# A change to a kernel

A Trainium2 kernel in Tile. Each change is traced through the code before it is run; then its result is given, and at the end why.

## The reference

~~~python
import math
import jax, jax.numpy as jnp
from jax import lax
import numpy as np
D_MODEL = 1024
BATCH = 1
SEQ = 1024
DEPTH = 1
D_BRANCH = D_MODEL
N_BRANCH = 3
CONV_K = 31
HGRN_HEAD = 128
HGRN_HEADS = D_BRANCH // HGRN_HEAD
HGRN_CHUNK = 64
FOX_HEAD = 64
FOX_HEADS = D_BRANCH // FOX_HEAD
Q_BLOCK = 128
EPS = 1e-6
SPLIT_SIZES = (D_BRANCH, D_BRANCH, D_BRANCH,
               D_BRANCH, D_BRANCH, D_BRANCH, D_BRANCH,
               D_BRANCH, D_BRANCH, D_BRANCH, D_BRANCH, FOX_HEADS,
               N_BRANCH * D_MODEL)
N_IN = sum(SPLIT_SIZES)
kernel_name = 'hybrid_conv_hgrn2_fox_gated'
def rms_norm(x, g):
    xf = x.astype(jnp.float32)
    y = xf * lax.rsqrt(jnp.mean(xf * xf, axis=-1, keepdims=True) + EPS)
    return (y * g.astype(jnp.float32)).astype(x.dtype)
def layer_norm(x, g, b):
    xf = x.astype(jnp.float32)
    mu = jnp.mean(xf, axis=-1, keepdims=True)
    var = jnp.mean(jnp.square(xf - mu), axis=-1, keepdims=True)
    y = (xf - mu) * lax.rsqrt(var + EPS)
    return (y * g.astype(jnp.float32) + b.astype(jnp.float32)).astype(x.dtype)
def conformer_conv(val, glu_gate, conv_w, conv_b, ln_g, ln_b):
    u = val * jax.nn.sigmoid(glu_gate)
    y = lax.conv_general_dilated(
        u, conv_w[:, None, :].astype(u.dtype), window_strides=(1,),
        padding=[(CONV_K - 1, 0)],
        dimension_numbers=('NWC', 'WIO', 'NWC'),
        feature_group_count=D_BRANCH) + conv_b
    return jax.nn.silu(layer_norm(y, ln_g, ln_b))
def hgrn2(q, f_pre, i, lb, norm_g):
    B, S, _ = q.shape
    H, Dh, C = HGRN_HEADS, HGRN_HEAD, HGRN_CHUNK
    nc = S // C
    f32 = jnp.float32
    qf = jax.nn.silu(q.astype(f32))
    z = f_pre.astype(f32)
    lbf = lb.astype(f32)
    f = lbf + (1.0 - lbf) * jax.nn.sigmoid(z)
    k = 1.0 - f
    log_f = jnp.logaddexp(jnp.log(lbf), jnp.log1p(-lbf) + jax.nn.log_sigmoid(z))
    v = i.astype(f32)
    def to_chunks(t):
        return t.reshape(B, nc, C, H, Dh).transpose(1, 0, 3, 2, 4)
    causal = jnp.tril(jnp.ones((C, C), dtype=bool))
    def step(state, xs):
        qc, kc, vc, gc = xs
        b = jnp.cumsum(gc, axis=2)
        diff = b[:, :, :, None, :] - b[:, :, None, :, :]
        decay = jnp.exp(jnp.where(causal[:, :, None], diff, -jnp.inf))
        scores = jnp.einsum('bhtd,bhsd,bhtsd->bhts', qc, kc, decay)
        o = (jnp.einsum('bhts,bhsv->bhtv', scores, vc)
             + jnp.einsum('bhtd,bhdv->bhtv', qc * jnp.exp(b), state))
        b_last = b[:, :, -1:, :]
        new_state = (jnp.exp(b_last[:, :, 0, :])[..., None] * state
                     + jnp.einsum('bhsd,bhsv->bhdv', kc * jnp.exp(b_last - b), vc))
        return new_state, o
    s0 = jnp.zeros((B, H, Dh, Dh), f32)
    _, o = lax.scan(step, s0, (to_chunks(qf), to_chunks(k), to_chunks(v), to_chunks(log_f)))
    o = o.transpose(1, 0, 3, 2, 4).reshape(B, S, H, Dh)
    o = o * lax.rsqrt(jnp.mean(o * o, axis=-1, keepdims=True) + EPS)
    o = o * norm_g.astype(f32).reshape(H, Dh)
    return o.reshape(B, S, D_BRANCH).astype(q.dtype)
def forgetting_attention(q, k, v, f_logit, qn_g, kn_g):
    B, S, _ = q.shape
    H, Dh = FOX_HEADS, FOX_HEAD
    f32 = jnp.float32
    qh = rms_norm(q.reshape(B, S, H, Dh), qn_g).transpose(0, 2, 1, 3)
    kh = rms_norm(k.reshape(B, S, H, Dh), kn_g).transpose(0, 2, 1, 3)
    vh = v.reshape(B, S, H, Dh).transpose(0, 2, 1, 3)
    F = jnp.cumsum(jax.nn.log_sigmoid(f_logit.astype(f32)), axis=1).transpose(0, 2, 1)
    nb = S // Q_BLOCK
    q_blocks = qh.reshape(B, H, nb, Q_BLOCK, Dh).transpose(2, 0, 1, 3, 4)
    F_blocks = F.reshape(B, H, nb, Q_BLOCK).transpose(2, 0, 1, 3)
    key_pos = jnp.arange(S)
    scale = 1.0 / math.sqrt(Dh)
    def block(args):
        qb, Fb, blk = args
        logits = jnp.einsum('bhqd,bhkd->bhqk', qb, kh).astype(f32) * scale
        logits = logits + Fb[..., None] - F[:, :, None, :]
        q_pos = blk * Q_BLOCK + jnp.arange(Q_BLOCK)
        logits = jnp.where(key_pos[None, :] <= q_pos[:, None], logits, -jnp.inf)
        p = jax.nn.softmax(logits, axis=-1).astype(vh.dtype)
        return jnp.einsum('bhqk,bhkd->bhqd', p, vh)
    out = lax.map(block, (q_blocks, F_blocks, jnp.arange(nb)))
    return out.transpose(1, 0, 3, 2, 4).reshape(B, S, D_BRANCH)
def setup_inputs(seed: int = 0) -> dict:
    key = jax.random.key(seed)
    ks = jax.random.split(key, 15)
    nrm = jax.random.normal
    return {
        'x': nrm(ks[0], (BATCH, SEQ, D_MODEL), jnp.float32),
        'norm_g': 1.0 + 0.02 * nrm(ks[1], (DEPTH, D_MODEL), jnp.float32),
        'w_in': nrm(ks[2], (DEPTH, D_MODEL, N_IN), jnp.float32) * D_MODEL ** -0.5,
        'conv_w': nrm(ks[3], (DEPTH, CONV_K, D_BRANCH), jnp.float32) * CONV_K ** -0.5,
        'conv_b': 0.02 * nrm(ks[4], (DEPTH, D_BRANCH), jnp.float32),
        'conv_ln_g': 1.0 + 0.02 * nrm(ks[5], (DEPTH, D_BRANCH), jnp.float32),
        'conv_ln_b': 0.02 * nrm(ks[6], (DEPTH, D_BRANCH), jnp.float32),
        'hgrn_lb_logits': 0.5 * nrm(ks[7], (DEPTH, D_BRANCH), jnp.float32),
        'hgrn_norm_g': 1.0 + 0.02 * nrm(ks[8], (DEPTH, D_BRANCH), jnp.float32),
        'fox_f_bias': 2.0 + 0.1 * nrm(ks[9], (DEPTH, FOX_HEADS), jnp.float32),
        'fox_qn_g': 1.0 + 0.02 * nrm(ks[10], (DEPTH, FOX_HEAD), jnp.float32),
        'fox_kn_g': 1.0 + 0.02 * nrm(ks[11], (DEPTH, FOX_HEAD), jnp.float32),
        'w_branch': nrm(ks[12], (DEPTH, N_BRANCH, D_BRANCH, D_MODEL), jnp.float32) * D_BRANCH ** -0.5,
        'w_out': nrm(ks[13], (DEPTH, D_MODEL, D_MODEL), jnp.float32) * (0.5 * D_MODEL ** -0.5),
    }
def reference(x, norm_g, w_in, conv_w, conv_b, conv_ln_g, conv_ln_b, hgrn_lb_logits,
              hgrn_norm_g, fox_f_bias, fox_qn_g, fox_kn_g, w_branch, w_out):
    B, S, _ = x.shape
    split_points = np.cumsum(SPLIT_SIZES)[:-1].tolist()
    p = jax.nn.softmax(hgrn_lb_logits.astype(jnp.float32), axis=0)
    cum = jnp.cumsum(p, axis=0)
    lower_bounds = cum - cum[0:1]
    for l in range(DEPTH):
        h = rms_norm(x, norm_g[l])
        proj = jnp.einsum('bsd,dn->bsn', h, w_in[l])
        (a_val, a_glu, a_gate, b_q, b_f, b_i, b_gate,
         c_q, c_k, c_v, c_gate, c_f, merge) = jnp.split(proj, split_points, axis=-1)
        ya = conformer_conv(a_val, a_glu, conv_w[l], conv_b[l], conv_ln_g[l], conv_ln_b[l]) * jax.nn.silu(a_gate)
        yb = hgrn2(b_q, b_f, b_i, lower_bounds[l], hgrn_norm_g[l]) * jax.nn.silu(b_gate)
        yc = forgetting_attention(c_q, c_k, c_v, c_f + fox_f_bias[l], fox_qn_g[l], fox_kn_g[l]) * jax.nn.silu(c_gate)
        branches = jnp.stack([ya, yb, yc], axis=2)
        branch_d = jnp.einsum('bskc,kcd->bskd', branches, w_branch[l])
        gates = jax.nn.sigmoid(merge.reshape(B, S, N_BRANCH, D_MODEL))
        mixed = jnp.sum(gates * branch_d, axis=2)
        x = x + jnp.einsum('bsd,de->bse', mixed, w_out[l])
    return x
_drawn_inputs = setup_inputs
def setup_inputs(seed=0):
    import zlib
    import numpy as np
    out = dict(_drawn_inputs(seed))
    spreads = {}
    factors = {'norm_g': 8.0,
     'conv_b': 32.439,
     'conv_ln_g': 48.739,
     'conv_ln_b': 48.325,
     'hgrn_norm_g': 37.629,
     'fox_f_bias': 8.0,
     'fox_qn_g': 8.0,
     'fox_kn_g': 8.0}
    for name, (base, spread) in spreads.items():
        noise = np.random.default_rng([zlib.crc32(name.encode()), seed]).standard_normal(out[name].shape)
        drawn = base * np.exp(spread * noise) if base else spread * noise
        out[name] = __import__('jax').numpy.asarray(drawn.astype(out[name].dtype))
    for name, factor in factors.items():
        out[name] = (out[name] * factor).astype(out[name].dtype)
    return out
~~~

## The kernel

This version passes the check below. Parts that the changes do not touch are left out, as marked.

~~~python
from contextlib import ExitStack
import concourse.bass as bass
import concourse.bass_isa as bass_isa
import concourse.tile as tile
from concourse import mybir
from concourse.masks import make_identity
F32 = mybir.dt.float32
F32R = mybir.dt.float32r
UI32 = mybir.dt.uint32
AF = mybir.ActivationFunctionType
ALU = mybir.AluOpType
PSUM = bass.MemoryType.PSUM
DRAM = bass.MemoryType.DRAM
AX = mybir.AxisListType.X
RMAX = bass_isa.ReduceOp.max
RADD = bass_isa.ReduceOp.add
P = 128
S = 1024
H2 = 512
KT = 8
EPS = 1e-6
NEG = -1e30
FW = 1056
NF1 = 10
NF2 = 8
RES = 5
HP = 300
NLB = 3
OGY = 3500.0
OGZ = 500.0
HGY = 300.0
ATY = 2500.0
OC = 1
OW = S - OC * P
OAT = 4
AHC = 3
ORD = "a0b1c"
AHB = 2
MASKNS = 400.0
ATTLAG = 0.0
NWARM = 16
class Free:
    def __init__(self):
        self.late, self.early, self.slot = [], [], {}
        self.count = 0
    def add(self, pool, n, name, early):
        (self.early if early else self.late).extend((pool, f"{name}{i}", early) for i in range(n))
    def n(self, late=False):
        return len(self.late) + (0 if late else len(self.early))
    def get(self, late=False, dt=F32):
        s = self.early.pop(0) if self.early and not late else self.late.pop(0)
        self.count += 1
        t = s[0].tile([P, FW], dt, name=f"{s[1]}_{self.count}", tag=s[1], bufs=1)
        self.slot[id(t)] = (s, t)
        return t
    def put(self, *ts):
        for t in ts:
            s = self.slot.pop(id(t))[0]
            (self.early if s[2] else self.late).append(s)
class Co:
    def __init__(self, gen, name):
        self.gen, self.name = gen, name
        self.last = 0.0
        self.ready = 0.0
        self.cond = None
        self.dve = False
class Sched:
    MARGIN = 1700.0
    def __init__(self, nc):
        self.nc = nc
        self.t = {"pe": 0.0, "act": 0.0, "dve": 0.0, "pool": 0.0}
        self.cos = []
        self.cur = None
        self.lin = None
        self.table = "-"
    def use(self, e, ns):
        c = self.cur
        s = max(self.t[e], c.last)
        self.t[e] = c.last = s + ns
    def mm(self, out, lhsT, rhs, start, stop, ns):
        if self.cur is self.lin:
            self.t["pe"] += ns
            self.cur.last = self.t["pe"]
        else:
            self.use("pe", ns)
        self.nc.tensor.matmul(out, lhsT=lhsT, rhs=rhs, start=start, stop=stop)
    def tr(self, out, in_, ident):
        self.use("pe", 110)
        self.nc.tensor.transpose(out, in_, ident)
    def act(self, out, in_, func, **kw):
        ns = 0.833 * in_.free_size() + 100 + 93 * (len(kw) > 0)
        want = {AF.Exp: "e", AF.Ln: "l", AF.Sigmoid: "s", AF.Tanh: "es"}.get(func)
        if want is not None and self.table not in want:
            self.table = want[0]
            ns += 1283
        self.use("act", ns)
        return self.nc.scalar.activation(out, in_, func, **kw)
    def tt(self, out, a, b, op):
        self.use("dve", 1.04 * out.free_size() + 65)
        self.nc.vector.tensor_tensor(out=out, in0=a, in1=b, op=op)
    def stt(self, out, a, s, b, op0, op1):
        self.use("dve", 1.04 * out.free_size() + 65)
        self.nc.vector.scalar_tensor_tensor(out=out, in0=a, scalar=s, in1=b, op0=op0, op1=op1)
    def ts(self, out, a, s1, s2, op0, op1):
        self.use("dve", 0.6 * out.free_size() + 65)
        self.nc.vector.tensor_scalar(out=out, in0=a, scalar1=s1, scalar2=s2, op0=op0, op1=op1)
    def cp(self, out, in_):
        self.use("dve", 0.6 * out.free_size() + 65)
        self.nc.vector.tensor_copy(out, in_)
    def pred(self, out, mask, data):
        self.use("dve", 1.04 * out.free_size() + 90)
        self.nc.vector.copy_predicated(out, mask, data)
    def start(self, gen, name, dve=False):
        c = Co(gen, name)
        c.dve = dve
        c.last = c.ready = self.cur.last if self.cur is not None else 0.0
        self.cos.append(c)
        return c
# ... lines 119 to 161 left out
def build(tc, x, norm_g, w_in, conv_w, conv_b, ln_g, ln_b, hgrn_g, f_bias, qn_g, kn_g,
# ... lines 163 to 171 left out
    const = ctx.enter_context(tc.tile_pool(name="const", bufs=1))
    wpool = ctx.enter_context(tc.tile_pool(name="wpool", bufs=2))
    f1pool = ctx.enter_context(tc.tile_pool(name="f1", bufs=1))
    psum = ctx.enter_context(tc.tile_pool(name="psum", bufs=2, space=PSUM))
    dram = ctx.enter_context(tc.tile_pool(name="dram", bufs=1, space=DRAM))
    hctx = ExitStack()
    hpool = hctx.enter_context(tc.tile_pool(name="hpool", bufs=1, side="right"))
    p1ctx, yctx = ExitStack(), ExitStack()
    banks = [psum.tile([P, H2], F32, name=f"bank{i}", bufs=1) for i in range(8)]
    lbanks, xbanks = banks[:NLB], banks[NLB:]
    def ps_lin():
        lbanks.append(lbanks.pop(0))
        return lbanks[-1]
    def bget(n):
        if len(xbanks) < n:
            yield lambda: len(xbanks) >= n
        return [xbanks.pop(0) for _ in range(n)]
    def bput(*ts):
        xbanks.extend(ts)
    ident = const.tile([P, P], F32, name="ident")
    make_identity(nc, ident)
    eps_t = const.tile([P, 1], F32, name="eps_t")
    nc.vector.memset(eps_t, EPS)
    warm = const.tile([P, 1], F32, name="warm")
    nc.scalar.activation(warm, eps_t, AF.Sqrt)
    eps4_t = const.tile([P, 1], F32, name="eps4_t")
    nc.vector.memset(eps4_t, 4 * EPS)
    one_t = const.tile([P, 1], F32, name="one_t")
    nc.vector.memset(one_t, 1.0)
    ones_bd = const.tile([P, P], F32R, name="ones_bd")
# ... lines 202 to 204 left out
    lvl = {m: const.tile([P, 192], F32, name=f"lvl{m}") for m in (2, 8)}
    lvl1 = const.tile([P, 64], F32, name="lvl1")
    vecs = const.tile([P, KT, 35], F32, name="vecs")
    taps = const.tile([P, KT, 31], F32, name="taps")
    lnh = const.tile([P, KT, 2], F32, name="lnh")
    ghalf = const.tile([P, KT, 1], F32, name="ghalf")
    gq = const.tile([P, 1], F32, name="gq")
    gk = const.tile([P, 1], F32, name="gk")
    fb = const.tile([16, 1], F32, name="fb")
    negF = const.tile([P, KT, 16], F32, name="negF")
    rk = const.tile([P, 2, KT, 2], F32, name="rk")
    sm = const.tile([P, 168], F32, name="sm")
    ss = const.tile([P, KT, 4], F32, name="ss")
    dgs = [const.tile([P, P], F32, name=f"dg{i}") for i in range(2)]
    for m in (2, 8):
        g = P // (4 * m)
        nc.gpsimd.memset(lvl[m], 1.0)
        lv = lvl[m].rearrange("p (g c) -> p g c", g=g)
        off = 0
        for j in range(3):
            w = (3 - j) * m
            v = lv[:, :, off:off + w]
            nc.gpsimd.affine_select(out=v, in_=v, pattern=[[-4 * m, g], [0, w]],
                                    compare_op=ALU.is_ge, fill=0.0, base=-j * m,
                                    channel_multiplier=1)
            nc.gpsimd.affine_select(out=v, in_=v, pattern=[[4 * m, g], [0, w]],
                                    compare_op=ALU.is_ge, fill=0.0, base=(j + 1) * m - 1,
                                    channel_multiplier=-1)
            off += w
    nc.gpsimd.memset(lvl1, 1.0)
    nc.gpsimd.affine_select(out=lvl1, in_=lvl1, pattern=[[-2, 64]], compare_op=ALU.is_equal,
                            fill=0.0, base=0, channel_multiplier=1)
    F = Free()
    F.add(f1pool, NF1, "fa", False)
    f2pool = p1ctx.enter_context(tc.tile_pool(name="f2", bufs=1))
    F.add(f2pool, NF2, "fb", True)
    Qst = [f2pool.tile([P, S], F32R, name=f"qst{h}") for h in range(2)]
    Khi = [f2pool.tile([P, S], F32R, name=f"khi{h}") for h in range(2)]
    Klo = [f2pool.tile([P, S], F32R, name=f"klo{h}") for h in range(2)]
    Gt = [f2pool.tile([P, 2 * KT, 96], F32, name=f"gt{h}") for h in range(2)]
    nc.vector.memset(Klo[0][64:128].bitcast(F32), 0.0)
    nc.vector.memset(Klo[1][0:64].bitcast(F32), 0.0)
    ydram = {b: dram.tile([KT, P, S], F32, name=f"y{b}") for b in "bc"}
    zdram = dram.tile([KT, P, S], F32, name="zdram")
    mdram = dram.tile([KT, P, S], F32, name="mdram")
    def need(n, late=False):
        return lambda: F.n(late) >= n
    def fput(*ts):
        F.put(*ts)
    class Job:
        def __init__(self, src, X, done, pre=None, narrow=False):
            self.src, self.X, self.done, self.pre, self.narrow = src, X, done, pre, narrow
            self.raw = self.hi = self.lo = None
    def fetch(j):
        j.raw = wpool.tile([P, KT, P], F32, name="wraw", tag="wraw", bufs=2)
        nc.sync.dma_start(out=j.raw, in_=j.src.rearrange("(k p) c -> p k c", p=P))
    def split(j, eng=nc.vector, pin=lambda ins: ins):
        j.hi = wpool.tile([P, KT, P], F32R, name="whi", tag="whi", bufs=2)
        if j.narrow:
            pin(nc.scalar.activation(j.hi, j.raw, AF.Copy))
            pin(eng.tensor_tensor(out=j.hi[:, :, 32:48], in0=j.raw[:, :, 0:16],
                                  in1=j.hi[:, :, 0:16].bitcast(F32), op=ALU.subtract))
            return
        j.lo = wpool.tile([P, KT, P], F32R, name="wlo", tag="wlo", bufs=2)
        with tc.high_priority(0 if sc.lin is None else HP):
            pin(nc.scalar.activation(j.hi, j.raw, AF.Copy))
            pin(eng.tensor_tensor(out=j.lo, in0=j.raw, in1=j.hi.bitcast(F32), op=ALU.subtract))
        sc.t["act"] += 950
        sc.t["dve"] += 1130
    def lin(jobs, hooks):
        seq = [(0, 0), (1, 0), (0, 1), (1, 1)] + [(n, h) for n in range(2, len(jobs)) for h in (0, 1)]
        for m, (n, half) in enumerate(seq):
# ... lines 277 to 280 left out
            for i in {0: (), 3: (2,)}.get(m, (n + 1,) if n > 1 and not half else ()):
                if i < len(jobs):
                    split(jobs[i])
            if not half and j.pre is not None:
                yield from j.pre()
            X = j.X()
# ... lines 287 to 302 left out
    def halves(a):
        if F.n() < 1:
            yield need(1)
        t = F.get(dt=F32R)
        hi, lo = t[:, 0:H2], t[:, H2:S]
        sc.act(hi, a, AF.Copy)
        sc.tt(lo, a, hi.bitcast(F32), ALU.subtract)
        return t, hi, lo
    def new_pair(c):
        return {"c": c}
    busy = {"K": False, "Q": False, "G": False}
    NEWTON = (-0.0625, 0.1875)
# ... lines 315 to 336 left out
    def fgate2():
        yield
        b = fg["F"]
        pt, = yield from bget(1)
        for k in range(KT):
            sc.tr(pt[:, k * 16:(k + 1) * 16], b[0:16, k * P:(k + 1) * P], ident[0:16, 0:16])
        sc.act(negF, pt[:, 0:128].rearrange("p (k h) -> p k h", k=KT), AF.Copy, scale=-1.0)
        fput(b)
        bput(pt)
    def q_pre(st):
        def f():
            yield need(2 + RES)
            st["qg"], st["sq"] = F.get(), F.get()
        return f
    def q_done(st):
        def f(half, hs, ps):
            sc.act(st["qg"][:, hs], ps, AF.Identity, scale=gq)
            sc.act(st["sq"][:, hs], ps, AF.Square)
        return f
    def k_pre(st):
        def f():
            yield lambda: F.n() >= 2 + RES and not busy["K"]
            busy["K"] = True
            st["sk"], st["y0"] = F.get(), F.get()
        return f
    def k_done(st):
        def f(half, hs, ps):
            for h in range(2):
                a = slice(h * 64, h * 64 + 64)
                b = slice(64 - h * 64, 128 - h * 64)
                sc.act(Khi[h][a, hs], ps[a, :], AF.Copy, scale=gk[a])
                sc.act(Khi[h][b, hs], ps[a, :], AF.Copy, scale=gk[a])
                sc.stt(Klo[h][a, hs], ps[a, :], gk[a], Khi[h][a, hs].bitcast(F32),
                       ALU.mult, ALU.subtract)
            sc.act(st["sk"][:, hs], ps, AF.Copy)
            if half == 1:
                sc.start(qkprep(st), f"qk{st['c']}")
# ... lines 374 to 430 left out
    def v_pre(st):
        def f():
            yield need(2 + RES)
            st["vT"], st["V"] = F.get(), F.get()
        return f
    def v_done(st, tag, cb):
        def f(half, hs, ps):
            sc.act(st["vT"][:, hs], ps, AF.Copy)
            if half == 1:
                sc.start(vprep(st, tag, cb), f"v{tag}{st['c']}")
        return f
# ... lines 442 to 456 left out
    def g_pre(st):
        def f():
            yield need(2 + RES)
            st["gt"], st["th"] = F.get(), F.get()
        return f
    def g_done(st):
        def f(half, hs, ps):
            sc.act(st["th"][:, hs], ps, AF.Tanh, scale=0.5)
            sc.stt(st["gt"][:, hs], st["th"][:, hs], 1.0, ps, ALU.add, ALU.mult)
            if half == 1:
                fput(st.pop("th"))
                st["g"] = True
        return f
    def att(st):
# ... lines 471 to 476 left out
        for i in (3, 2, 1, 0):
            yield need(i + 2)
            T = [F.get() for _ in range(i + 1)]
            MB = F.get()
# ... lines 481 to 507 left out
    def soft(st, i, T, MB, blks):
        c = st["c"]
        M = MB[:, 0:H2].rearrange("p (h t) -> p h t", h=2)
        B = MB[:, H2:S].rearrange("p (h t) -> p h t", h=2)
        V = st["V"]
        def fold(op):
            if i:
                sc.tt(M, blks[0], blks[1], op)
            else:
                sc.cp(M, blks[0])
            for j in range(2 if i else 1, 2 * i + 2):
                v = M if j < 2 * i + 1 else M[:, :, P:256]
                sc.tt(v, v, blks[j], op)
        dg = T[i][:, 0:768].rearrange("p (h t) -> p h t", h=2)
        for a in (0, 256):
            v = dg[:, :, a:a + P]
            sc.use("pool", MASKNS)
            nc.gpsimd.affine_select(out=v, in_=v, pattern=[[0, 2], [1, P]], compare_op=ALU.is_ge,
                                    fill=NEG, base=0, channel_multiplier=-1)
        fold(ALU.max)
        sc.use("pool", 3600)
        nc.gpsimd.partition_all_reduce(MB[:, H2:S], MB[:, 0:H2], P, RMAX)
        yield 0
        for k in range(i):
# ... lines 532 to 540 left out
        sc.use("pool", 3600)
        nc.gpsimd.partition_all_reduce(MB[:, H2:S], MB[:, 0:H2], P, RADD)
        sc.cur.last = mark
        ts_ = slice(256 * i, 256 * i + 256)
# ... lines 545 to 561 left out
        if st["left"] == 0:
            L, O = st["L"][:, 0:S], st["O"][:, 0:S]
# ... lines 564 to 569 left out
    def bq_pre(st):
        def f():
            yield lambda: F.n() >= 1 + RES and not busy["G"]
            busy["G"] = True
            st["sg"] = F.get()
        return f
    def bq_done(st):
        def f(half, hs, ps):
            sg = st["sg"][:, hs]
            sc.act(sg, ps, AF.Tanh, scale=0.5)
            sc.stt(Gt[0][:, half * 8:half * 8 + 8, 0:64], sg.rearrange("p (c t) -> p c t", c=8),
                   1.0, ps.rearrange("p (c t) -> p c t", c=8), ALU.add, ALU.mult)
            if half == 1:
                fput(st.pop("sg"))
        return f
    def bf_pre(st):
        def f():
            yield need(2 + RES)
            st["f"], st["k0"] = F.get(), F.get()
        return f
    def bf_done(st):
        def f(half, hs, ps):
            sc.act(st["f"][:, hs], ps, AF.Sigmoid)
            sc.act(st["k0"][:, hs], ps, AF.Sigmoid, scale=-1.0)
        return f
    def hgrn(st):
# ... lines 596 to 604 left out
        Sv = Ss[:, 0:S].rearrange("p (c t) -> p c t", c=KT)
        sc.nc.gpsimd.memset(Ss[:, 0:S], 0.0)
        sc.tt(G0[:, :, 64:96], q0[:, :, :, 1], f4[:, :, :, 1], ALU.mult)
        qa2 = qa[:, 0:S].rearrange("p (c g e) -> p c g e", c=2 * KT, e=2)
# ... lines 609 to 618 left out
        def half_levels(cp, kk, G):
            ps, = yield from bget(1)
            pv = ps[:, 0:384].rearrange("p (c x) -> p c x", c=4)
            for q in range(4):
                for r in range(2):
                    e = 8 * cp + 2 * q + r
                    sc.mm(pv[r * 64:(r + 1) * 64, q, :], kk[:, e * 64:(e + 1) * 64], G[:, e, :],
                          True, True, 150)
            return ps, pv
# ... lines 628 to 640 left out
        for li, (m, Tm, Um, Tn) in enumerate(((2, T2, U2, T8), (8, T8, U8, T32),
                                              (32, T32, U32, T128))):
            n = S // m
            G = n // 4
# ... lines 645 to 756 left out
        sc.use("pool", 7200)
        nc.gpsimd.partition_all_reduce(Ss[:, 0:S], KN[:, 0:S], P, RADD)
        sc.act(KN[:, 0:S], Ss[:, 0:S], AF.Ln, scale=1.0 / P, bias=eps4_t)
        sc.act(KN[:, 0:S], KN[:, 0:S], AF.Exp, scale=-0.5)
# ... lines 761 to 766 left out
    def glu_pre(st):
        def f():
            yield need(2, True)
            st["th"], st["u"] = F.get(True), F.get(True)
            nc.gpsimd.memset(st["u"][:, 0:30], 0.0)
        return f
    def glu_done(st):
        def f(half, hs, ps):
            sc.act(st["th"][:, hs], ps, AF.Tanh, scale=0.5)
        return f
    def val_done(st):
        def f(half, hs, ps):
            sc.stt(st["u"][:, 30 + half * H2:30 + (half + 1) * H2], st["th"][:, hs], 1.0, ps,
                   ALU.add, ALU.mult)
            if half == 1:
                fput(st.pop("th"))
                sc.start(conv(st), f"conv{st['c']}", dve=True)
        return f
# ... lines 785 to 804 left out
    def lnstats():
        yield need(3)
        mean, ssq, zt = cv["sum"], F.get(), [F.get(), F.get()]
        sc.use("pool", 7200)
        nc.gpsimd.partition_all_reduce(ssq[:, 0:S], mean[:, 0:S], P, RADD)
        sc.act(mean[:, 0:S], ssq[:, 0:S], AF.Copy, scale=1.0 / 1024)
        for c in range(KT):
# ... lines 812 to 825 left out
        sc.use("pool", 7200)
        nc.gpsimd.partition_all_reduce(var, w, P, RADD)
        sc.act(w, var, AF.Ln, scale=1.0 / 1024, bias=eps_t)
        sc.act(rs, w, AF.Exp, scale=-0.5)
# ... lines 830 to 836 left out
    Y = {}
    def yload(b):
        yield lambda: "pool" in Y and Y["free"]
        Y["free"] = False
        for k in range(KT):
# ... lines 842 to 845 left out
            sc.use("pool", 2300)
            nc.gpsimd.tensor_tensor(out=Y["lo"][k], in0=t[:, 0:S], in1=Y["hi"][k].bitcast(F32),
                                    op=ALU.subtract)
            fput(t)
# ... lines 850 to 852 left out
    def merge_pre(b, j):
        def f():
            yield need(1, True)
            mg[b, j] = F.get(True)
        return f
    def merge_done(b, j):
        def f(half, hs, ps):
            sc.act(mg[b, j][:, hs], ps, AF.Tanh, scale=0.5)
        return f
    def br_pre(b, j):
        def f():
# ... lines 864 to 867 left out
            if b == "a":
                yield lambda: cv.get("ya") == KT
                if "mix" not in Y:
                    hctx.close()
                    mp = ctx.enter_context(tc.tile_pool(name="mix", bufs=1, side="right"))
                    Y["mix"] = [[mp.tile([P, S], F32R, name=f"mx{n}{k}") for k in range(KT)]
                                for n in ("hi", "lo")]
            else:
                yield lambda: Y.get(b)
        return f
    def br_done(b, j):
        def f(half, hs, ps):
            th = mg[b, j][:, hs]
            sc.stt(th, th, 1.0, ps, ALU.add, ALU.mult)
            if b != "c":
                sc.tt(th, th, mg[b, j, "old"][:, hs], ALU.add)
            if b == "a":
                mh, ml = Y["mix"][0][j][:, hs], Y["mix"][1][j][:, hs]
                sc.act(mh, th, AF.Copy, scale=0.5)
                sc.stt(ml, th, 0.5, mh.bitcast(F32), ALU.mult, ALU.subtract)
            else:
                nc.sync.dma_start(out=mdram[j, :, hs], in_=th)
            if half == 1:
                if b != "c":
                    fput(mg[b, j, "old"])
                fput(mg[b, j])
                if j == KT - 1:
                    Y["free"] = True
                    if b == "a":
                        Y["end"] = True
                elif b == "a" and j == OAT:
                    sc.start(oprep(), "oprep")
        return f
    def yX():
        return [Y["hi"], Y["lo"]]
    def ag_pre(st):
        def f():
            yield lambda: cv.get("done") and Y["free"] and F.n() >= 4
            st["gt"], st["th"], st["z"], st["w"] = (F.get() for _ in range(4))
            nc.sync.dma_start(out=st["z"][:, 0:S], in_=zdram[st["c"]])
        return f
    def ag_done(st):
        def f(half, hs, ps):
            c = st["c"]
            th, gt = st["th"][:, hs], st["gt"][:, hs]
            sc.act(th, ps, AF.Tanh, scale=0.5)
            sc.stt(gt, th, 1.0, ps, ALU.add, ALU.mult)
            if half == 1:
                z, w = st["z"][:, 0:S], st["w"][:, 0:S]
                th, gt = st["th"][:, 0:S], st["gt"][:, 0:S]
                sc.tt(z, z, cv["rs"][:, 0:S], ALU.mult)
                sc.act(th, z, AF.Tanh, scale=lnh[:, c, 0:1], bias=lnh[:, c, 1:2])
                sc.ts(w, z, vecs[:, c, 32:33], vecs[:, c, 33:34], ALU.mult, ALU.add)
                sc.stt(w, th, 1.0, w, ALU.add, ALU.mult)
                sc.stt(w, w, 0.25, gt, ALU.mult, ALU.mult)
                sc.act(Y["hi"][c], w, AF.Copy)
                sc.tt(Y["lo"][c], w, Y["hi"][c].bitcast(F32), ALU.subtract)
                fput(*(st[n] for n in ("gt", "th", "z", "w")))
                cv["ya"] = c + 1
                if c == KT - 1:
                    fput(cv["rs"])
        return f
    def o_pre(st):
        def f():
            yield need(3)
            st["t"], st["x"], st["o"] = F.get(), F.get(), F.get()
            c = st["c"]
            nc.sync.dma_start(out=st["x"][:, 0:S].rearrange("p (i e) -> p i e", i=KT),
                              in_=x[:, c * P:(c + 1) * P].rearrange("(i p) e -> p i e", p=P))
        return f
    def o_done(st):
        def f(half, hs, ps):
            sc.act(st["t"][:, hs], ps, AF.Copy)
            sc.start(ofin(st, half, hs), f"o{st['c']}")
        return f
    def ofin(st, half, hs):
        yield
        c = st["c"]
        ps, = yield from bget(1)
        for q in range(4):
            k = half * 4 + q
            sc.tr(ps[:, q * P:(q + 1) * P], st["t"][:, k * P:(k + 1) * P], ident)
        sc.tt(st["o"][:, hs], ps, st["x"][:, hs], ALU.add)
        bput(ps)
        nc.sync.dma_start(
            out=out[half * H2:(half + 1) * H2, c * P:(c + 1) * P].rearrange("(i p) e -> p i e", p=P),
            in_=st["o"][:, hs].rearrange("p (i e) -> p i e", i=4))
        if half == 1:
            fput(st["t"], st["x"], st["o"])
    od = {}
    def oprep():
        raws = []
        for c in range(OC, KT):
            yield need(1)
            t = F.get()
            nc.sync.dma_start(out=t[:, 0:S].rearrange("p (k c) -> p k c", k=KT),
                              in_=w_out[:, c * P:(c + 1) * P].rearrange("(k p) c -> p k c", p=P))
            raws.append(t)
        yield lambda: Y.get("end")
        yctx.close()
        wp = ctx.enter_context(tc.tile_pool(name="wo", bufs=1))
        od["hi"], od["lo"] = (wp.tile([P, KT, OW], F32R, name=n) for n in ("wohi", "wolo"))
        for i, t in enumerate(raws):
            cs = slice(i * P, (i + 1) * P)
            v = t[:, 0:S].rearrange("p (k c) -> p k c", k=KT)
            sc.act(od["hi"][:, :, cs], v, AF.Copy)
            sc.tt(od["lo"][:, :, cs], v, od["hi"][:, :, cs].bitcast(F32), ALU.subtract)
            fput(t)
            yield 0
        od["ok"] = True
    def odirect():
        yield lambda: od.get("ok")
        mh, ml = Y["mix"]
        parts = [(o, min(H2, OW - o)) for o in range(0, OW, H2)]
        for i in range(KT):
            yield need(2)
            xt, ot = F.get(), F.get()
            ts_ = slice(i * P, (i + 1) * P)
            nc.sync.dma_start(out=xt[:, 0:OW], in_=x[ts_, OC * P:])
            pss = [ps_lin() for _ in parts]
            for k in range(KT):
                for a, b, first, last in ((mh, "hi", True, False), (mh, "lo", False, False),
                                          (ml, "hi", False, True)):
                    for ps, (o, n) in zip(pss, parts):
                        sc.mm(ps[:, 0:n], a[k][:, ts_], od[b][:, k, o:o + n], first and k == 0,
                              last and k == KT - 1, n * 0.42 + 3)
                if k in (3, 7):
                    yield 0
            for ps, (o, n) in zip(pss, parts):
                sc.tt(ot[:, o:o + n], ps[:, 0:n], xt[:, o:o + n], ALU.add)
            nc.sync.dma_start(out=out[ts_, OC * P:], in_=ot[:, 0:OW])
            fput(xt, ot)
    def col(o, c, w=P):
        return w_in[:, o * S + c * P:o * S + c * P + w]
    jobs = []
    jobs.append(Job(w_in[:, 11 * S:11 * S + P], hX, fgate_done, lambda: iter([need(3)]),
                    narrow=True))
    t128 = [const.tile([P, KT], F32, name=f"t128_{i}") for i in range(2)]
    for c in range(KT):
        sa, sb = new_pair(c), new_pair(c)
        sb["T128"] = t128[c % 2]
        jobs.append(Job(col(7, c), hX, q_done(sa), q_pre(sa)))
        jobs.append(Job(col(8, c), hX, k_done(sa), k_pre(sa)))
        jobs.append(Job(col(9, c), hX, v_done(sa, "c", (lambda s: lambda: sc.start(att(s), f"att{s['c']}"))(sa)), v_pre(sa)))
        jobs.append(Job(col(10, c), hX, g_done(sa), g_pre(sa)))
        jobs.append(Job(col(3, c), hX, bq_done(sb), bq_pre(sb)))
        jobs.append(Job(col(4, c), hX, bf_done(sb), bf_pre(sb)))
        jobs.append(Job(col(5, c), hX, v_done(sb, "b", (lambda s: lambda: sc.start(hgrn(s), f"hg{s['c']}"))(sb)), v_pre(sb)))
        jobs.append(Job(col(6, c), hX, g_done(sb), g_pre(sb)))
    def swap():
        yield lambda: prog["c"] == KT and prog["b"] == KT and len(F.early) == NF2
        F.early = []
        p1ctx.close()
        yp = yctx.enter_context(tc.tile_pool(name="yp", bufs=1))
        Y["hi"] = [yp.tile([P, S], F32R, name=f"yhi{k}") for k in range(KT)]
        Y["lo"] = [yp.tile([P, S], F32R, name=f"ylo{k}") for k in range(KT)]
        Y["pool"], Y["free"] = True, True
        sc.start(yload("c"), "yloadc")
    def conv_jobs(c):
        s = {"c": c}
        return [Job(col(1, c), hX, glu_done(s), glu_pre(s)), Job(col(0, c), hX, val_done(s))]
    def mcol(b, j):
        o = 11 * S + 16 + "abc".index(b) * S + j * P
        return w_in[:, o:o + P]
    def mjob(b, j):
        return Job(mcol(b, j), hX, merge_done(b, j), merge_pre(b, j))
    def bjob(b, j):
        i = "abc".index(b)
        return Job(w_branch[i][:, j * P:(j + 1) * P], yX, br_done(b, j), br_pre(b, j))
    for o in ORD:
        jobs += conv_jobs(int(o)) if o in "01" else [mjob("c", "abcd".index(o))]
    for j in range(KT):
        jobs.append(bjob("c", j))
        if j + 2 < KT:
            jobs += conv_jobs(j + 2)
        if j + AHC < KT:
            jobs.append(mjob("c", j + AHC))
    jobs += [mjob("b", j) for j in range(AHB)]
    for j in range(KT):
        jobs.append(bjob("b", j))
        if j + AHB < KT:
            jobs.append(mjob("b", j + AHB))
    for c in range(KT):
        s = {"c": c}
        jobs.append(Job(col(2, c), hX, ag_done(s), ag_pre(s)))
    jobs += [mjob("a", j) for j in range(KT)]
    jobs += [bjob("a", j) for j in range(KT)]
    for c in range(OC):
        s = {"c": c}
        jobs.append(Job(w_out[:, c * P:(c + 1) * P], lambda: Y["mix"], o_done(s), o_pre(s)))
    hT = [hpool.tile([P, KT, S], F32R, name=n) for n in ("hT_hi", "hT_lo")]
    xts = [F.get(True) for _ in range(KT)]
    gbc, vst = F.get(True), F.get(True)
    sq = F.get()
    xgs = [F.get() for _ in range(4)]
    xg = xgs + xts[4:]
    for i in range(KT):
        nc.sync.dma_start(out=xts[i][:, 0:S], in_=x[i * P:(i + 1) * P, :])
        if i == 0:
            nc.sync.dma_start(out=gbc[:, 0:S], in_=norm_g.broadcast_to([P, S]))
        if i in (3, 5):
            fetch(jobs[(i - 3) // 2])
    keep = tc.keep_in_program_order
    sbanks = banks[:7]
    for _ in range(NWARM):
        nc.tensor.matmul(banks[7][:, 0:P], lhsT=ident, rhs=ident, start=True, stop=True)
    pts = {}
    def col3(i):
        return [ss[:, i, n:n + 1] for n in range(3)]
    def x_sq(i, pin):
        pin(nc.scalar.activation(sq[:, 0:S], xts[i][:, 0:S], AF.Square, accum_out=ss[:, i, 0:1]))
    def x_sqrt(i, pin):
        v, r, _ = col3(i)
        pin(nc.vector.tensor_scalar(out=v, in0=v, scalar1=1.0 / S, scalar2=EPS, op0=ALU.mult,
                                    op1=ALU.add))
        pin(nc.scalar.activation(r, v, AF.Sqrt))
    def x_g(i, pin):
        e = nc.gpsimd if i % 2 else nc.vector
        pin(e.tensor_tensor(out=xg[i][:, 0:S], in0=xts[i][:, 0:S], in1=gbc[:, 0:S], op=ALU.mult))
    def x_newton(i, pin):
        v, r, e = col3(i)
        pin(nc.vector.reciprocal(r, r))
        pin(nc.vector.scalar_tensor_tensor(out=e, in0=r, scalar=v, in1=r, op0=ALU.mult,
                                           op1=ALU.mult))
        pin(nc.vector.tensor_scalar(out=e, in0=e, scalar1=-0.5, scalar2=1.5, op0=ALU.mult,
                                    op1=ALU.add))
    def x_dg(i, pin):
        v, r, e = col3(i)
        x_newton(i, pin)
        pin(nc.vector.tensor_scalar(out=dgs[i % 2], in0=ident, scalar1=r, scalar2=e,
                                    op0=ALU.mult, op1=ALU.mult))
    def x_rows(i, pin):
        v, r, e = col3(i)
        xt = xg[i][:, 0:S]
        x_newton(i, pin)
        if i % 2:
            pin(nc.vector.tensor_scalar(out=xt, in0=xt, scalar1=r, scalar2=e, op0=ALU.mult,
                                        op1=ALU.mult))
        else:
            pin(nc.vector.tensor_tensor(out=r, in0=r, in1=e, op=ALU.mult))
            pin(nc.vector.scalar_tensor_tensor(out=xt, in0=xts[i][:, 0:S], scalar=r,
                                               in1=gbc[:, 0:S], op0=ALU.mult, op1=ALU.mult))
    def x_mm(i, pin):
        for hb in range(2):
            sbanks.append(sbanks.pop(0))
            pt = pts[i, hb] = sbanks[-1]
            for q in range(4):
                kk = hb * 4 + q
                o, a = pt[:, q * P:(q + 1) * P], xg[i][:, kk * P:(kk + 1) * P]
                if i < 4:
                    pin(nc.tensor.matmul(o, lhsT=a, rhs=dgs[i % 2], start=True, stop=True))
                else:
                    pin(nc.tensor.transpose(o, a, ident))
    def x_out(i, hb, pin):
        dst = [h[:, hb * 4:hb * 4 + 4, i * P:(i + 1) * P] for h in hT]
        pv = pts[i, hb].rearrange("p (a b) -> p a b", a=4)
        pin(nc.scalar.activation(dst[0], pv, AF.Copy))
        pin(nc.vector.tensor_tensor(out=dst[1], in0=pv, in1=dst[0].bitcast(F32), op=ALU.subtract))
    K = keep
    x_sq(0, K), x_sqrt(0, K), x_g(0, K), x_dg(0, K), x_mm(0, K)
    x_sq(1, K), x_sqrt(1, K), x_g(1, K), x_dg(1, K), x_mm(1, K)
    x_sq(2, K), x_sqrt(2, K), x_g(2, K), x_dg(2, K), x_mm(2, K)
    x_sq(3, K), x_sqrt(3, K), x_g(3, K), x_dg(3, K), x_out(0, 0, K), x_mm(3, K)
    x_out(0, 1, K), split(jobs[0], nc.gpsimd, K)
    for i in (1, 2, 3):
        x_out(i, 0, K), x_out(i, 1, K)
    def free(ins):
        return ins
    def x_two(i):
        for n in (i, i + 1):
            x_sq(n, K)
            if n % 2:
                x_g(n, K)
            x_sqrt(n, K), x_rows(n, K)
        if i == 4:
            split(jobs[1], nc.gpsimd, K)
    def x_two_out(i):
        sbanks[:] = xbanks[:4]
        for n in (i, i + 1):
            x_mm(n, free)
            for hb in range(2):
                x_out(n, hb, free)
        if i == 6:
            fput(gbc, sq, *xts[4:])
    x_two(4)
    x_two(6)
    nc.sync.dma_start(out=vst[0:31, 0:S], in_=conv_w[0])
    for r, a in ((31, conv_b), (32, ln_g), (33, ln_b), (34, hgrn_g)):
        nc.sync.dma_start(out=vst[r:r + 1, 0:S], in_=a)
    for h in range(2):
        for dst, a in ((gq, qn_g), (gk, kn_g)):
            nc.sync.dma_start(out=dst[h * 64:(h + 1) * 64, :], in_=a[0].unsqueeze(1))
    nc.sync.dma_start(out=fb, in_=f_bias[0].unsqueeze(1))
    pt = xbanks[0]
    for k in range(KT):
        nc.tensor.transpose(pt[:, k * 35:(k + 1) * 35], vst[0:35, k * P:(k + 1) * P],
                            ident[0:35, 0:35])
    nc.vector.tensor_copy(vecs, pt[:, 0:KT * 35].rearrange("p (k r) -> p k r", k=KT))
    nc.vector.tensor_scalar(out=taps, in0=vecs[:, :, 0:31], scalar1=0.5, scalar2=None,
                            op0=ALU.mult)
    nc.vector.tensor_scalar(out=lnh, in0=vecs[:, :, 32:34], scalar1=0.5, scalar2=None,
                            op0=ALU.mult)
    nc.vector.tensor_scalar(out=ghalf, in0=vecs[:, :, 34:35], scalar1=0.5, scalar2=None,
                            op0=ALU.mult)
    fput(vst, *xgs, *xts[0:4])
    sc.start(swap(), "swap")
    def yb():
        yield lambda: Y.get("c") and Y["free"]
        sc.start(yload("b"), "yloadb")
    sc.start(yb(), "yb")
    sc.run(lin(jobs, {0: lambda: x_two_out(4), 1: lambda: x_two_out(6)}))
    ctx.close()
    return sc
_INS = ["x", "norm_g", "w_in", "conv_w", "conv_b", "conv_ln_g", "conv_ln_b", "hgrn_norm_g",
        "fox_f_bias", "fox_qn_g", "fox_kn_g", "w_branch", "w_out"]
_OUTS = [((1, 1024, 1024), "float32")]
def kernel(**inputs):
    import numpy as _np
    import concourse.bacc as _bacc
    import concourse.tile as _tile
    from concourse import mybir as _mybir
    from concourse.bass_utils import run_bass_kernel_spmd as _run
    nc = _bacc.Bacc("TRN2", target_bir_lowering=False, num_devices=1)
    arrays, args = {}, []
    for name in _INS:
        a = _np.ascontiguousarray(inputs[name])
        arrays[f"in_{name}_dram"] = a
        args.append(nc.dram_tensor(f"in_{name}_dram", a.shape, _mybir.dt.from_np(a.dtype), kind="ExternalInput").ap())
    for i, (shape, dtype) in enumerate(_OUTS):
        dt = _mybir.dt.from_np(_np.dtype(dtype))
        args.append(nc.dram_tensor(f"out_{i}_dram", shape, dt, kind="ExternalOutput").ap())
    with _tile.TileContext(nc, schedule_with_timeline_sim=True) as tc:
        build(tc, *args)
    r = _run(nc, [arrays], core_ids=[0])
    got = tuple(r.results[0][f"out_{i}_dram"] for i in range(len(_OUTS)))
    return got[0]
~~~

## The check

Each version is built for the chip and then run in the instruction-level simulator with its race detector on. The run must end, and the outputs must be finite and agree with the reference within bounds. A version can fail by a data race, a semaphore race, a deadlock, NaN or inf, wrong values, a read of memory that it has not written, or a refusal by the build. The simulator fills memory that was never written with NaN and refuses most reads of bytes that still belong to an earlier tile. Tile gives a tile its slot at its first write; tiles of one tag take their slots in the order in which the code first writes them, while other ready work may be reordered; a deadlock over slots is found when the kernel is built.

## Change 1, to the kernel above

~~~diff
--- before.py
+++ after.py
@@ -1127,18 +1127,15 @@
     x_sq(0, K), x_sqrt(0, K), x_g(0, K), x_dg(0, K), x_mm(0, K)
     x_sq(1, K), x_sqrt(1, K), x_g(1, K), x_dg(1, K), x_mm(1, K)
     x_sq(2, K), x_sqrt(2, K), x_g(2, K), x_dg(2, K), x_mm(2, K)
-    x_sq(3, K), x_sqrt(3, K), x_g(3, K), x_dg(3, K), x_out(0, 0, K), x_mm(3, K)
-    x_out(0, 1, K), split(jobs[0], nc.gpsimd, K)
-    for i in (1, 2, 3):
-        x_out(i, 0, K), x_out(i, 1, K)
+    x_sq(3, K), x_sqrt(3, K), x_g(3, K), x_dg(3, K), x_mm(3, K)
+    x_out(0, 0, K), x_out(1, 0, K), split(jobs[0], nc.gpsimd, K)
+    for i, hb in ((2, 0), (3, 0), (0, 1), (1, 1), (2, 1), (3, 1)):
+        x_out(i, hb, K)
     def free(ins):
         return ins
     def x_two(i):
-        for n in (i, i + 1):
-            x_sq(n, K)
-            if n % 2:
-                x_g(n, K)
-            x_sqrt(n, K), x_rows(n, K)
+        x_sq(i, K), x_sqrt(i, K), x_sq(i + 1, K), x_g(i + 1, K), x_sqrt(i + 1, K)
+        x_rows(i, K), x_rows(i + 1, K)
         if i == 4:
             split(jobs[1], nc.gpsimd, K)
     def x_two_out(i):
~~~

### Trace

1. The diff, hunk by hunk.
 - Line `x_sq(3, K) ... x_mm(3, K)`: `x_out(0, 0, K)` is removed from in front of `x_mm(3, K)`. This touches the PSUM banks of `sbanks`, the `pts` table and `hT`.
 - Next line: `x_out(0, 0, K), x_out(1, 0, K), split(jobs[0], nc.gpsimd, K)` now follows `x_mm(3, K)`. It touches tag `whi` for job 0.
 - Loop: the remaining six evacuations of tiles 0 to 3 go in the order (2,0), (3,0), (0,1), (1,1), (2,1), (3,1).
 - `x_two(i)`: the two tiles' statistics are issued first, then `x_rows(i)` and `x_rows(i + 1)`. It touches `sq`, `ss`, `xts`, `xg` and `gbc`.

2. Coverage of the evacuations. New set: (0,0), (1,0), (2,0), (3,0), (0,1), (1,1), (2,1), (3,1). That is eight, each pair once. Each writes `h[:, hb * 4:hb * 4 + 4, i * P:(i + 1) * P]` of hi and lo. Every block of `hT` for tokens 0 to 511 is still written, so no NaN from unwritten bytes arises here.

3. Which bank does each `x_mm` use? The lines are `sbanks = banks[:7]`, then per half `sbanks.append(sbanks.pop(0))` and `pt = pts[i, hb] = sbanks[-1]`. By hand, starting from [0,1,2,3,4,5,6]:
 - `x_mm(0)`: hb 0 takes bank 0, hb 1 takes bank 1.
 - `x_mm(1)`: banks 2 and 3.
 - `x_mm(2)`: banks 4 and 5.
 - `x_mm(3)`: hb 0 takes bank 6; the list is now [0,1,...,6] again, and hb 1 takes bank 0.
 Eight halves over seven banks, so `pts[0, 0]` and `pts[3, 1]` are the same tile, `banks[0]`. Bank 7 is kept for the warm-up matmuls and is not in the list.

4. Is bank 0 emptied before its second use? Before the change, `x_out(0, 0, K)` stood just ahead of `x_mm(3, K)`, so its reads of bank 0 came first in program order. After the change the order is `x_mm(3, K)`, then `x_out(0, 0, K)`. The writes of `x_mm(3)` with hb = 1 are four matmuls, q = 0 to 3, on `pt[:, q * P:(q + 1) * P]`. Together they cover columns 0 to 511, the whole bank. Each has `start=True`, so by the Trainium skill (PSUM — Partial Sum Buffer) it clears the written bits and overwrites the data rather than adding. Nothing of tile 0's half survives.

5. Could the framework still save tile 0's half? The bank tiles are allocated once, `psum.tile([P, H2], F32, name=f"bank{i}", bufs=1)`, and are reused as the same object. No new tile is requested, so no slot release or wait protects the older content. Dependencies are derived from the order of accesses as traced: the second write of bank 0 is a write after write against `x_mm(0)`, with both on the tensor engine, and `x_out(0, 0)` becomes a read after the second write. The read waits for `x_mm(3)`. The accesses are ordered, so this is neither a race nor a bank collision; it is simply a read of the later value.

6. What is then computed? `x_out(0, 0)` copies bank 0 into `hT_hi[:, 0:4, 0:128]` and writes the residual into `hT_lo`. Correct content is the transposed normalized rows 0 to 127, channels 0 to 511. Actual content is rows 384 to 511, channels 512 to 1023, since tile 3 with hb = 1 uses kk = 4 to 7. `x_out(3, 1)` later reads the same bank and is right for its own place. So one block of the hidden activations, half of the channels of the first 128 tokens, holds other finite data. `hX` feeds every projection of `lin`; the body of `lin` is partly left out, but the jobs all take `hX`, and no printed line rewrites `hT` for those tokens.

7. Could the other seven halves be hurt as well? Banks 1 to 6 are each used once within the first four tiles. The later `x_two_out` sets `sbanks[:] = xbanks[:4]`, which is banks 3, 4, 5, 6, and its calls come as hooks of `lin` after all eight evacuations. Those stay ordered behind the reads. The only clash is bank 0.

8. The diagonals: `x_dg(3)` writes `dgs[1]`, last read by `x_mm(1)`, and `x_mm(3)` reads it after. `x_dg(2)` writes `dgs[0]` after `x_mm(0)`. Traced order is unchanged here, closed.

9. The moved `split(jobs[0], ...)`. Job 0 is narrow: an ACT copy of `raw` to `hi`, then a GpSimd subtraction into `hi[:, :, 32:48]`. All operands are SBUF, so GpSimd's bar on PSUM is no obstacle here. `fetch(jobs[0])` was issued at i = 3 of the load loop, ahead of it. It is still the first `whi` and job 1 the second, so two buffers suffice. Can the pinned order form a cycle? ACT order: squares, the square roots, `x_out(0,0)`, `x_out(1,0)`, the split copy, further outs. Each depends only on instructions traced earlier, on PE, DVE or a DMA, so no cycle forms.

10. `x_two(4)`: `x_sq(4)`, `x_sqrt(4)`, `x_sq(5)`, `x_g(5)`, `x_sqrt(5)`, `x_rows(4)`, `x_rows(5)`. Does `x_g(5)`, which writes `xg[5]` in place since `xg = xgs + xts[4:]`, come after the square that needs raw `xts[5]`? Yes, `x_sq(5)` precedes it. `x_rows(4)` reads raw `xts[4]`, never multiplied by `gbc` beforehand because 4 is even, and writes the scaled result in place. Columns `ss[:, 4, 0:3]` and `ss[:, 5, 0:3]` are separate, so delaying `x_rows(4)` past tile 5's statistics loses nothing. `sq` is output scratch only. `x_two(6)` behaves the same with tiles 6 and 7. This hunk keeps every value.

11. Size of the error. Tokens 0 to 127 get projections whose contraction takes 512 of 1024 channels from unrelated rows. These are order-one normalized values scaled by `norm_g`, multiplied by factor 8. The error is of the size of the signal, and tokens 0 to 127 also feed later tokens through the conv window, attention and recurrence. A comparison bound cannot absorb this.

12. Weighing. The only fault found is bank 0 overwritten by `x_mm(3)` hb 1 before `x_out(0, 0)` reads it. It is certain on every schedule, since the tracked order makes the read follow the overwrite. It raises no race, hang, NaN or build refusal: the accesses are ordered, written and in bounds. The forecast is a run that ends with finite but wrong outputs.

Verdict before the run: it gives wrong values (chance of passing: 2 in 100).

### Result

The version gave wrong values.

~~~text
output 0 (1, 1024, 1024): relative error 4.592e-01 (under 2e-2 is asked for); farthest at (0, 78, 225): -261.9353332519531 for 342.3074951171875
~~~

## Trying a fix

Steps 3 to 6 found this fault: token 78 of the message lies in the corrupted token range, and 4.592e-01 suits it. A repair must give the eighth live half its own bank; widening `sbanks` does so and keeps the new evacuation order, which moving `x_out(0, 0, K)` back would not.

~~~diff
--- before.py
+++ after.py
@@ -1069,5 +1069,5 @@
             fetch(jobs[(i - 3) // 2])
     keep = tc.keep_in_program_order
-    sbanks = banks[:7]
+    sbanks = banks[:8]
     for _ in range(NWARM):
         nc.tensor.matmul(banks[7][:, 0:P], lhsT=ident, rhs=ident, start=True, stop=True)
~~~

Eight halves now use eight different banks, and `x_mm(3)` with hb 1 takes bank 7. The 16 warm-up matmuls write that bank earlier on the same engine and nothing reads their result; `start=True` overwrites it. No new PSUM space is needed. `x_two_out` still uses banks 3 to 6, and later users of bank 7 are traced after `x_out(3, 1)`. The remaining risk is a fault hidden in the moved statistics or split, which looks small. Chance of passing: 95 in 100.

The patched version passed the check.

The pass confirms that eight banks for eight halves remove the overwrite; the patched version was not run on a chip. The patch cures the fault and keeps the whole change. It gives up only the separation of bank 7 from the warm-up matmuls, whose products no printed line reads. Putting `x_out(0, 0, K)` back ahead of `x_mm(3, K)` would mend it too, at the cost of part of the new order.

## Why change 1 failed

The rule that decides the case comes from the code: content of a bank that is still needed must be read before a later write replaces it, and the rotated seven-entry list `sbanks = banks[:7]` comes back to its first bank at the eighth half. In the kernel before the change, `x_out(0, 0, K)` stood ahead of `x_mm(3, K)` and protected that bank. A chip executing the changed order would give the same wrong block (not run).

The trace in hindsight. Step 3 decided it, by counting eight halves over seven banks; steps 4 to 6 followed the overwrite to the misplaced block. One statement is false: step 6 says that the jobs all take `hX`, but `bjob` passes `yX` and the `w_out` job passes `lambda: Y["mix"]`. Those inputs are computed from projections that do take `hX`, so the forecast stands. Step 7's "which is banks 3, 4, 5, 6" holds if nothing has taken from `xbanks` when the hooks run, which rests on left-out lines of `lin` and `run`. The patched version keeps the moved `split` and the new `x_two`, so the doubts of steps 9 and 10 are settled for the simulator. The trace named no second fault.

To carry over. When evacuations are moved behind later matmuls over a hand-rotated list of PSUM tiles, check for each reuse of a tile that every needed read of its earlier content comes before the new write in program order; reusing the same tile object brings ordering but does not preserve the old content.
